# A change to a kernel

A Trainium2 kernel in raw Bass. Each change is traced through the code before it is run; then its result is given, and at the end why.

## The inputs

From the reference program:

~~~python
D_MODEL = 1024
BATCH = 1
SEQ = 512
DEPTH = 1
DEC_BATCH = 8
DEC_SEQ = 4
PAST_LEN = 1024
PAGE_SIZE = 128
MIX_WIDTH = D_MODEL
MLA_HEADS = 8
MLA_V_DIM = 64
MLA_NOPE_DIM = 64
MLA_ROPE_DIM = 32
MLA_Q_LORA = 256
MLA_KV_LORA = 128
MLA_WIDTH = MLA_HEADS * MLA_V_DIM
NSA_HEADS = 8
NSA_KV_HEADS = 2
NSA_HEAD_DIM = 64
NSA_GROUP = NSA_HEADS // NSA_KV_HEADS
NSA_WIDTH = NSA_HEADS * NSA_HEAD_DIM
NSA_KV_WIDTH = 2 * NSA_KV_HEADS * NSA_HEAD_DIM
CMP_BLOCK = 32
CMP_STRIDE = 16
SEL_BLOCK = 64
SEL_TOP_N = 16
WINDOW = 512
Q_BLOCK = 128
ROPE_THETA = 10000.0
RMS_EPS = 1e-6
LN_EPS = 1e-5
NEG_INF = -1e30
MLA_SCALE = (MLA_NOPE_DIM + MLA_ROPE_DIM) ** -0.5
NSA_SCALE = NSA_HEAD_DIM ** -0.5
ALPHA = (2 * DEPTH) ** 0.25
BETA = (8 * DEPTH) ** -0.25
IN_SPLITS = (MLA_Q_LORA, MLA_KV_LORA, MLA_ROPE_DIM, MLA_WIDTH, NSA_WIDTH, NSA_KV_WIDTH, NSA_KV_WIDTH, NSA_KV_WIDTH, 3 * NSA_HEADS, NSA_WIDTH)
kernel_name = 'hymba_mla_nsa_deepnorm_step'
~~~

The reference program's inputs, by name, type and shape:

~~~text
x_prompt: float32 [1, 512, 1024]
x_sample: float32 [8, 4, 1024]
cache_mla: float32 [1, 80, 128, 160]
cache_cmp_kv: float32 [1, 80, 128, 2, 2, 64]
cache_sel_kv: float32 [1, 80, 128, 2, 2, 64]
state_win_kv: float32 [1, 8, 512, 2, 2, 64]
page_table: int32 [8, 8]
w_in: float32 [1, 1024, 2744]
q_norm_g: float32 [1, 256]
w_uq: float32 [1, 256, 768]
kv_norm_g: float32 [1, 128]
w_uk: float32 [1, 128, 512]
w_uv: float32 [1, 128, 512]
cmp_pos_emb: float32 [1, 32, 2, 64]
cmp_w1: float32 [1, 2, 32, 64, 64]
cmp_b1: float32 [1, 2, 64]
cmp_w2: float32 [1, 2, 64, 64]
w_o: float32 [1, 1024, 1024]
ln_g: float32 [1, 1024]
ln_b: float32 [1, 1024]
~~~

## The kernel

This version passes the check below. Parts that the changes do not touch are left out, as marked.

~~~python
import math
from contextlib import ExitStack
import numpy as np
import concourse.bass as bass
from concourse import mybir
from concourse.alu_op_type import AluOpType as ALU
F32 = mybir.dt.float32
I32 = mybir.dt.int32
ACT = mybir.ActivationFunctionType
AX_X = mybir.AxisListType.X
P = 128
D_MODEL = 1024
SEQ = 512
DEC_B, DEC_T = 8, 4
PAST = 1024
PAGE = 128
PAGES = PAST // PAGE
NS_TOK = DEC_B * DEC_T
NTOK = SEQ + NS_TOK
PT = SEQ // P
NT = PT + 1
ST = PT
KC = D_MODEL // P
H = 8
G, HG = 2, 4
HD = 64
NOPE, ROPE, KVL, QL = 64, 32, 128, 256
QH = NOPE + ROPE
ROW = KVL + ROPE
MW = H * HD
KVW = 2 * G * HD
# ... lines 32 to 61 left out
def constants():
# ... lines 63 to 67 left out
    for t in range(NT):
        r = rows(t)
        pos = np.arange(r) + P * t if t < PT else PAST + np.arange(r) % DEC_T
# ... lines 71 to 85 left out
    for g in range(NG):
        s = np.arange(NS_TOK)
        b = GB * g + p // RB
        ok = (s[None, :] // DEC_T == b[:, None]) & (s[None, :] % DEC_T <= tok[:, None])
# ... lines 90 to 98 left out
class Uses:
    def __init__(self, n, bank0, steps, count):
        self.n, self.bank0, self.base, at = n, bank0, {}, 0
        for step in steps:
            if count(*step):
                self.base[step] = at
                at += count(*step)
    def at(self, *step, j=0):
        return self.base[step] + j
def weave(a, b):
    out, done, total = [], [0.0, 0.0], [sum(w for _, w in x) for x in (a, b)]
    at = [0, 0]
# ... lines 111 to 117 left out
KINDS = ("pcmp", "psel", "pwin", "pmla")
UNITS = ([(i, kind, h) for i in range(PT) for kind in KINDS[:3] for h in range(G if kind == "pcmp" else H)]
         + [(i, "pmla", h) for i in range(PT) for h in range(H)])
NU, N_NSA = len(UNITS), len(UNITS) - PT * H
BRANCHES = []
# ... lines 123 to 129 stand in the diff
BANKS_OF = {k: n // 4 for k, n in PAGES_OF.items()}
KEYS_T = {"mla": 4, "sel": 2, "win": 1}
def plan():
# ... lines 133 to 151 left out
    for t in range(NT):
        def chunks(k, half):
# ... lines 154 to 163 left out
    for n, x in enumerate(ITEMS):
# ... lines 165 to 183 left out
        if c:
            a, g = c
            mixed = body[:a]
# ... lines 187 to 208 left out
        i, kind, _ = UNITS[min(m, NU - 1)]
# ... lines 210 to 217 left out
    for m in range(N_NSA, NU + V_LAG):
        steps += slot(m)
        k, h = divmod(m - N_NSA, H)
        if h == 1 and k + 1 < PT:
            steps.append(("qup", k + 1))
        if h == 4 and k + 1 < PT:
            steps.append(("qh", k + 1))
        for n, m0 in OUT_AT.items():
            for d, kind in ((0, "mix"), (1, "out"), (2, "root"), (3, "norm_y")):
                if m - N_NSA == m0 + d:
                    steps.append((kind, n))
    steps += [(kind, NT - 1) for kind in ("mix", "out", "root", "norm_y")]
# ... lines 230 to 237 stand in the diff
def t_uses(kind, *a):
    if kind == "post":
        return 2 if a[0] == B_Q else 1
    if kind == "keys":
# ... lines 242 to 248 stand in the diff
def o_uses(kind, *a):
    return int(kind == "cmpout" or (kind == "pv" and a[0] != "win") or (kind == "pvalue" and spare_bank(*UNITS[a[0]])))
def v_uses(kind, *a):
    return int(kind == "pvalue" and UNITS[a[0]][2] == 0 and not spare_bank(*UNITS[a[0]]))
def build(nc, io):
    STEPS = plan()
# ... lines 255 to 260 stand in the diff
    LOADS = [(("sel", 0, 2), 5, None), (("sel", 0, 3), 6, None), (("sel", 0, 0), 4, ("mla", 0)),
             (("sel", 0, 1), 3, ("mla", 0)), (("win", 0, 0), 2, ("mla", 1)), (("win", 0, 1), 1, ("mla", 1)),
             (("sel", 1, 0), 0, ("mla", 1)), (("sel", 1, 1), 4, ("sel", 0)), (("sel", 1, 2), 3, ("sel", 0)),
# ... lines 264 to 272 left out
    with ExitStack() as ctx:
        def sb(name, parts, cols, dt=F32):
            return ctx.enter_context(nc.sbuf_tensor(name, [parts, cols], dt))
        def sem(name):
            return ctx.enter_context(nc.semaphore(name))
        psum = ctx.enter_context(nc.psum_tensor("psum", [P, 8, 512], F32))
        def bank_of(pool, u):
            return psum[:, pool.bank0 + u % pool.n, :]
# ... lines 281 to 283 left out
        wuk = sb("wuk", P, H * NOPE)
        wuv = sb("wuv", P, H * HD)
        w2 = sb("w2", HD, 2 * HD)
        b1 = sb("b1", HD, 2)
# ... lines 288 to 294 left out
        krT = sb("krT", QH, NTOK)
# ... lines 296 to 315 left out
        zs = zsil[:, :].rearrange("p (t n) -> p t n", t=NT)
# ... lines 317 to 347 left out
        hid = take(512, HD).rearrange("p (k g n) -> p k g n", k=2, g=G)
# ... lines 349 to 370 left out
        KT = take(4096, QH).rearrange("p (h n) -> p h n", h=H)
# ... lines 372 to 375 left out
        acc = bufA[:, 4896 - MW:4896]
        ezr = rtmp[:, :].rearrange("p (s n) -> p s n", s=2)
        otmp = rtmp[:, 512:1024]
# ... lines 379 to 393 left out
        biasv = take(2, HD)
        nmp = take(4 * H).rearrange("p (s h) -> p s h", s=4)
        lp = take(4 * H).rearrange("p (s h) -> p s h", s=4)
        coef = take(H)
# ... lines 398 to 404 stand in the diff
            eng.wait_ge(pool.full[u % pool.n], u // pool.n + 1)
        def wait_copied(eng, pool, u):
            eng.wait_ge(pool.free[u % pool.n], u // pool.n + 1)
        c_land = [sem(f"c_land{i}") for i in range(2)]
        m_land = [sem(f"m_land{i}") for i in range(DEC_B)]
        r_land = [sem(f"r_land{i}") for i in range(7)]
        sel_read = sem("sel_read")
        ident_in, const_in, page_in, wsmall_in, pos_in, wo_in, ln_in = (
            sem(n) for n in ("ident_in", "const_in", "page_in", "wsmall_in", "pos_in", "wo_in", "ln_in"))
        x_in = [sem(f"x_in{i}") for i in range(2)]
        w_in = [sem(f"w_in{i}") for i in range(2)]
        y_in = [sem(f"y_in{i}") for i in range(2)]
        y_out = [sem(f"y_out{i}") for i in range(2)]
        cmp_out, rows_out, win_copy, grow_out, grow_in = (
            sem(n) for n in ("cmp_out", "rows_out", "win_copy", "grow_out", "grow_in"))
        roped = sem("roped")
        sqrt_done = sem("sqrt_done")
        normed = sem("normed")
        z_recip = sem("z_recip")
        z_done = sem("z_done")
        gate_done = sem("gate_done")
        h_shift, h_exp, h_done = sem("h_shift"), sem("h_exp"), sem("h_done")
        q_roped = sem("q_roped")
        bd_ready = sem("bd_ready")
# ... lines 429 to 435 stand in the diff
        act_own, dve_own, pool_own = sem("act_own"), sem("dve_own"), sem("pool_own")
        def own(eng, s):
            count = [0]
            def f(ins):
                count[0] += 1
                ins.then_inc(s, 1)
                eng.wait_ge(s, count[0])
            return f
        def nchunks(t):
# ... lines 445 to 458 stand in the diff
            return [(j, cuts[j], cuts[j + 1]) for j in range(4)]
        def value_bank(i, kind):
            pool = O if spare_bank(i, kind) else V
            return pool, pool.at("pvalue", UNITS.index((i, kind, 0)))
        def z_of(b, t):
            r = rows(t)
            return (zs[0:r, t, 0:MW], zs[0:r, t, MW:]) if b == B_ZMLA else (zs[0:r, t, MW:], ezr[0:r, (t + 1) % 2])
# ... lines 466 to 478 left out
        def _(sp):
# ... lines 480 to 483 left out
            def load_w(b):
                if b >= 2:
                    wait_full(sp, A, A.at("proj", b - 2, NT - 1))
# ... lines 487 to 490 left out
                return sp.value_load(ptab[0:1, b * PAGES + k:b * PAGES + k + 1], min_val=0,
                                     max_val=io["cache_mla"].shape[1] - 1)
# ... lines 493 to 499 stand in the diff
                        "a b (c s) k g d -> (a b c) (s k g d)", s=CMP_S)).then_inc(c_land[t % 2], 16)
                    return
# ... lines 502 to 520 left out
            sp.dma_start(wuk[:, :], io["w_uk"][0]).then_inc(wsmall_in, 16)
# ... lines 522 to 532 left out
            with nc.allow_non_contiguous_dma(reason="128 values"):
                sp.dma_start(b1[:, :], io["cmp_b1"][0].rearrange("k e -> e k")).then_inc(wsmall_in, 16)
# ... lines 535 to 545 left out
            for t in range(NT):
                wait_copied(sp, A, A.at("proj", B_CMPSEL, t))
# ... lines 548 to 557 left out
            for t in range(NT):
                sp.wait_ge(normed, t + 1)
                sp.wait_ge(roped, t + 1)
                dst = io["p_mla"][0, 0, t * P:(t + 1) * P] if t < PT else io["s_mla"][0].rearrange("b t f -> (b t) f")
                sp.dma_start(dst, row3[0:rows(t), t, :]).then_inc(rows_out, 16)
            sp.wait_ge(gate_done, NT)
            with nc.allow_non_contiguous_dma(reason="768 values"):
                sp.dma_start(gdram.rearrange("b (t h) -> t b h", h=H),
# ... lines 566 to 575 stand in the diff
                r = rows(t)
                dst = (io["p_sel"][0, 0, t * P:(t + 1) * P] if t < PT
                       else io["s_sel"][0].rearrange("b t k g d -> (b t) k g d"))
                sp.dma_start(dst.rearrange("t k g d -> t (k g d)"), kv3[0:r, t, KVW:2 * KVW]).then_inc(rows_out, 16)
                if t < PT:
# ... lines 581 to 586 left out
            for what, k, last in LOADS:
                if last is None:
                    wait_full(sp, A, A.at("proj", B_ZNSA, NT - 1))
                elif last[0] == "sel":
                    sp.wait_ge(sel_read, last[1] + 1)
                else:
                    wait_full(sp, O, O.at("pv", *(("sel", last[1]) if last[0] == "win" else last)))
# ... lines 594 to 602 left out
            wait_full(sp, A, A.at("score", *ITEMS[-1], 0))
            sp.dma_start(lng, io["ln_g"][0].partition_broadcast(P)).then_inc(ln_in, 16)
            sp.dma_start(lnb, io["ln_b"][0].partition_broadcast(P)).then_inc(ln_in, 16)
            wait_full(sp, O, O.at("pv", "sel", NG - 1))
            sp.dma_start(wo, io["w_o"][0].rearrange("(c p) n -> p c n", p=P)).then_inc(wo_in, 16)
            wait_full(sp, T, T.at("onsa"))
# ... lines 609 to 621 left out
            sp.wait_ge(rows_out, 16 * (NT + 2 * PT + 1 + DEC_B))
        @block.tensor
        def _(pe):
            def claim(pool, u):
                if u >= pool.n:
                    pe.wait_ge(pool.free[u % pool.n], u // pool.n)
                return bank_of(pool, u)
            def turn(out, in_):
                return pe.transpose(out, in_, ident[0:in_.shape[0], 0:in_.shape[0]])
            def turn_x(t):
                pe.wait_ge(x_in[t % 2], 16 * (t // 2 + 1))
                r = rows(t)
                for j in range(2):
# ... lines 635 to 639 left out
                    ins.then_inc(T.full[u % T.n], 1)
            def project(b, t):
# ... lines 642 to 657 left out
                ins.then_inc(A.full[u % A.n], 1)
            def post(b, t):
                r = rows(t)
                if b == B_MLA:
# ... lines 662 to 668 left out
                    turn(bank[0:QH, 3 * r:4 * r], row3[0:r, t, ROW - QH:ROW]).then_inc(T.full[u % T.n], 1)
                elif b == B_Q:
                    for v, src in enumerate((qraw, qrot)):
                        if v == 0:
                            wait_copied(pe, A, A.at("proj", b, t))
# ... lines 674 to 679 left out
                        ins.then_inc(T.full[u % T.n], 1)
                else:
                    pe.wait_ge(roped, 3 * NT + t + 1)
                    u = T.at("post", b, t)
                    bank = claim(T, u)
                    turn(bank[:, 0:r], kv3[0:r, t, KVW:KVW + G * HD])
                    turn(bank[:, r:2 * r], kv3[0:r, t, 2 * KVW:2 * KVW + G * HD]).then_inc(T.full[u % T.n], 1)
            def turn_chunks(t, k, half):
                n = nchunks(t)
                if k == 0 and half == 0:
# ... lines 690 to 712 stand in the diff
                bank = claim(O, u)
                wk, wv = w2[:, 0:HD], w2[:, HD:2 * HD]
                for g in range(G):
                    pe.matmul(bank[g * HD:(g + 1) * HD, 0:n], wk, hid[:, 0, g, 0:n], start=True, stop=True)
                for g in range(G):
                    if t < PT:
                        for s in range(2):
                            o = P + (s * G + g) * HD
                            ins = pe.matmul(bank[0:CH, o:o + HD], hid[:, 1, g, s * CH:(s + 1) * CH], wv,
# ... lines 722 to 726 left out
                ins.then_inc(O.full[u % O.n], 1)
            def query_up(first, q, r, half):
# ... lines 729 to 733 left out
                ins.then_inc(S.full[u % S.n], 1)
# ... lines 735 to 740 left out
            def turn_keys(kind, g, b):
# ... lines 742 to 747 left out
                for j in range(KEYS_T[kind]):
# ... lines 749 to 759 left out
                    ins.then_inc(T.full[u % T.n], 1)
            def score(kind, g, b):
# ... lines 762 to 765 left out
                for j in range(BANKS_OF[kind]):
# ... lines 767 to 774 left out
                    if b == GB - 1:
                        ins.then_inc(A.full[u % A.n], 1)
            def score_new(kind, g):
                u = S.at("new", kind, g)
                cols, new = slice(g * P, (g + 1) * P), slice(SEQ, NTOK)
# ... lines 780 to 786 left out
                ins.then_inc(S.full[u % S.n], 1)
# ... lines 788 to 797 left out
            def weigh(kind, g):
# ... lines 799 to 803 left out
                if kind == "mla":
                    new, v = row3[0:NS_TOK, ST, 0:KVL], slice(0, KVL)
                else:
                    col = KVW if kind == "sel" else 2 * KVW
                    new, v = kv3[0:NS_TOK, ST, col + G * HD:col + KVW], slice(G * HD, KVW)
# ... lines 809 to 818 left out
                ins.then_inc(sel_read if kind == "sel" else O.full[u % O.n], 1)
            def scores(n):
# ... lines 821 to 824 left out
                if kind == "pcmp":
                    if h == 0 and i == 0:
                        wait_copied(pe, O, O.at("cmpout", NT - 1))
# ... lines 828 to 830 left out
                elif kind == "pmla":
                    if h == 0:
                        for j in range(2):
                            wait_copied(pe, T, T.at("qh", i, j=j))
                    if h == 0 and i == 0:
                        for j in range(HG):
                            wait_copied(pe, S, S.at("kup", j))
                        pe.wait_ge(key_rows, 2)
                    ins = pe.matmul(bank[:, 0:keys], QT[:, i % 2, h, :], KT[:, h, 0:keys], start=True, stop=True)
                else:
                    if h == 0 and i == 0:
                        pe.wait_ge(pad_ready, 1 + int(kind == "pwin"))
# ... lines 843 to 845 left out
                ins.then_inc(S.full[u % S.n], 1)
            def turn_p(n):
# ... lines 848 to 853 left out
                ins.then_inc(T.full[u % T.n], 1)
            def values(n):
# ... lines 856 to 858 left out
                wait_copied(pe, T, T.at("pturn", n))
# ... lines 860 to 862 left out
                else:
                    if kind == "pmla" and h == 0 and i == 0:
                        for t in range(PT):
                            wait_copied(pe, S, S.at("vup", t))
# ... lines 867 to 874 left out
                if n + 1 == NU or UNITS[n + 1][:2] != (i, kind):
                    ins.then_inc(pool.full[u % pool.n], 1)
            pe.wait_ge(ident_in, 16)
            for step in STEPS:
# ... lines 879 to 885 left out
                elif kind == "pos":
                    pe.wait_ge(const_in, 16)
                    pe.wait_ge(pos_in, 32)
                    u = T.at("pos")
                    bank = claim(T, u)
                    for k in range(2):
                        ins = turn(bank[:, 16 * k:16 * k + 16], peN[:, k * P:(k + 1) * P])
                    ins.then_inc(T.full[u % T.n], 1)
# ... lines 894 to 908 stand in the diff
                    hidden(*a)
                elif kind == "cmpout":
                    compress_out(*a)
                elif kind == "wuk":
                    u = T.at(*step)
                    bank = claim(T, u)
                    for c in range(4):
                        h = 4 * a[0] + c
                        ins = turn(bank[0:NOPE, c * P:(c + 1) * P], wuk[:, h * NOPE:(h + 1) * NOPE])
                    ins.then_inc(T.full[u % T.n], 1)
# ... lines 919 to 921 left out
                elif kind == "qhead":
# ... lines 923 to 927 left out
                    ins.then_inc(T.full[u % T.n], 1)
                elif kind == "qlat":
                    for j in range(2):
                        wait_copied(pe, T, T.at("wuk", j))
                    wait_copied(pe, T, T.at("qhead"))
# ... lines 933 to 937 left out
                    ins.then_inc(S.full[u % S.n], 1)
                elif kind == "keys":
                    turn_keys(*a)
                elif kind == "score":
                    if step == ("score", "mla", 0, 0):
                        wait_copied(pe, S, S.at("qlat"))
# ... lines 944 to 952 left out
                elif kind == "oturn":
                    wait_copied(pe, O, O.at("pv", *a))
                    u = T.at(*step)
                    turn(claim(T, u)[:, 0:P], orow).then_inc(T.full[u % T.n], 1)
                elif kind == "omla":
                    wait_copied(pe, T, T.at("oturn", "mla", NG - 1))
# ... lines 959 to 964 left out
                    ins.then_inc(S.full[u % S.n], 1)
                elif kind == "cscore":
# ... lines 967 to 974 left out
                    ins.then_inc(S.full[u % S.n], 1)
                elif kind == "cturn":
# ... lines 977 to 980 left out
                    turn(bank[0:CH, P:2 * P], Pc[:, CH:2 * CH]).then_inc(T.full[u % T.n], 1)
                elif kind == "imp0":
                    wait_copied(pe, T, T.at("cturn", a[0]))
                    u = S.at(*step)
                    pe.matmul(claim(S, u)[:, 0:SEL_TILES], PcT[:, 0, :], C("imap")[0:CH, :], start=True,
                              stop=True).then_inc(S.full[u % S.n], 1)
                elif kind == "imp1":
                    wait_copied(pe, S, S.at("imp0", a[0]))
                    u = S.at(*step)
                    pe.matmul(claim(S, u)[:, 0:SEL_TILES], C("headsum"), impr, start=True,
                              stop=True).then_inc(S.full[u % S.n], 1)
                elif kind == "onsa":
                    wait_copied(pe, T, T.at("oturn", "sel", NG - 1))
# ... lines 994 to 997 left out
                    ins.then_inc(T.full[u % T.n], 1)
                elif kind == "kup":
                    j = a[0]
                    u = S.at(*step)
                    pe.matmul(claim(S, u), wuk[:, j * P:(j + 1) * P], ckvT[:, 0:SEQ], start=True,
                              stop=True).then_inc(S.full[u % S.n], 1)
                elif kind == "vup":
                    t = a[0]
                    u = S.at(*step)
                    pe.matmul(claim(S, u), ckvT[:, t * P:(t + 1) * P], wuv[:, :], start=True,
                              stop=True).then_inc(S.full[u % S.n], 1)
# ... lines 1009 to 1011 left out
                elif kind == "qh":
                    pe.wait_ge(q_roped, a[0] + 2)
                    for half in range(2):
# ... lines 1015 to 1019 left out
                        ins.then_inc(T.full[u % T.n], 1)
                elif kind == "pscore":
                    scores(*a)
                elif kind == "pturn":
# ... lines 1024 to 1026 left out
                elif kind == "mix":
                    n, t = a[0], ORDER[a[0]]
                    r = rows(t)
                    if n == 0:
# ... lines 1031 to 1037 stand in the diff
                        for c in range(4):
                            ins = turn(bank[:, c * r:(c + 1) * r], zs[0:r, t, (4 * j + c) * P:(4 * j + c + 1) * P])
                        ins.then_inc(T.full[u % T.n], 1)
                elif kind == "out":
# ... lines 1042 to 1046 left out
                    if n == 0:
# ... lines 1048 to 1054 left out
                        ins.then_inc(S.full[u % S.n], 1)
                        continue
                    for half in range(2):
# ... lines 1058 to 1062 left out
                        ins.then_inc(S.full[u % S.n], 1)
        @block.scalar
        def _(act):
            ok = own(act, act_own)
            def arrive(pool, u):
                wait_full(act, pool, u)
                return bank_of(pool, u)
            def block_out(b, t):
# ... lines 1071 to 1078 left out
                if b == B_MLA:
# ... lines 1080 to 1084 left out
                    wait_copied(act, A, u)
# ... lines 1086 to 1126 left out
            def query_out(u, r, half):
                act.copy(qm[0:r, half * 4 * QH:(half + 1) * 4 * QH],
                         arrive(S, u)[0:r, 0:4 * QH]).then_inc(S.free[u % S.n], 1)
# ... lines 1130 to 1161 left out
            for step in STEPS:
# ... lines 1163 to 1168 left out
                    block_out(*a)
                elif kind == "chunks":
                    t, k, half = a
# ... lines 1172 to 1184 stand in the diff
                        query_out(S.at(*step) + half, NS_TOK, half)
                elif kind == "qlat":
                    u = S.at("qlat")
# ... lines 1188 to 1202 left out
                elif kind == "pv" and a[0] == "mla":
                    u = O.at(*step)
                    act.copy(orow, arrive(O, u)[:, 0:P]).then_inc(O.free[u % O.n], 1)
# ... lines 1206 to 1208 left out
                elif kind == "kup":
# ... lines 1210 to 1212 left out
                    act.copy(KT[0:NOPE, 2 * j + 1, :], bank[NOPE:P, :]).then_inc(S.free[u % S.n], 1)
# ... lines 1214 to 1216 left out
                elif kind == "qh":
                    u = T.at(*step, j=0)
                    act.copy(QT[:, a[0] % 2, 0:4, :],
                             arrive(T, u)[0:QH, :].rearrange("p (h n) -> p h n", h=4)).then_inc(T.free[u % T.n], 1)
# ... lines 1221 to 1230 left out
                elif kind == "root":
                    n, r = a[0], rows(ORDER[a[0]])
                    act.wait_ge(y_var, n + 1)
                    act.activation(lnr[0:r, n % 2:n % 2 + 1], bnag[0:r, n % 2, 1:2], ACT.Sqrt,
                                   bias=C("eps")[0:r, 1:2]).then_inc(y_sqrt, 1)
        @block.vector
        def _(dve):
            ok = own(dve, dve_own)
            def arrive(pool, u):
                wait_full(dve, pool, u)
                return bank_of(pool, u)
            def four(bank, n):
                return bank[:, 0:4 * n].rearrange("p (c n) -> p c n", c=4)
            def work_on(b, t):
                r = rows(t)
                u = A.at("proj", b, t)
                if b == B_MLA:
# ... lines 1248 to 1254 left out
                    dve.scalar_tensor_tensor(out=a[:, 0:QL], in0=a[:, 0:QL], scalar=rstd[0:r, t, 0:1],
                                             in1=gains[0:r, 0:QL], op0=ALU.mult, op1=ALU.mult).then_inc(normed, 1)
                elif b == B_WINGATE:
                    wait_copied(dve, A, u)
# ... lines 1259 to 1261 left out
            def post_out(b, t):
                r, c0 = rows(t), t * P
                u = T.at("post", b, t)
                if b == B_MLA:
# ... lines 1266 to 1268 left out
                    dve.tensor_copy(krT[NOPE:QH, c0:c0 + r], bank[NOPE:QH, 3 * r:4 * r]).then_inc(T.free[u % T.n], 1)
# ... lines 1270 to 1277 left out
            def compressed(t):
                u = O.at("cmpout", t)
                bank = arrive(O, u)
                if t < PT:
# ... lines 1282 to 1284 left out
                else:
                    ok(dve.memset(vcbd, 0.0))
                    dve.tensor_copy(kcT[:, SEQ:NTOK], bank[:, 0:CHP])
                    for hh in range(HG):
                        s = slice(hh * CHP, (hh + 1) * CHP)
                        ins = dve.tensor_copy(vcbd[s, :, hh * HD:(hh + 1) * HD],
# ... lines 1291 to 1298 stand in the diff
                dve.memset(hid[:, :, :, n - 1:n], 0.0)
                for k in range(2):
# ... lines 1301 to 1307 stand in the diff
                e, h = hez[:, :, :, 0:n], hid[:, :, :, 0:n]
                ok(dve.tensor_scalar(e, e, 1.0, None, ALU.add))
                ok(dve.reciprocal(e, e))
                dve.tensor_tensor(h, h, e, ALU.mult).then_inc(h_done, 1)
            def minimum(pool, u, out, src, mask, scale, least):
                dve.tensor_tensor_reduce(out, src, mask, -scale, CLAMP, ALU.add, ALU.min, least).then_inc(
                    pool.free[u % pool.n], 1)
            def newest(kind, g):
                u, at = S.at("new", kind, g), PAGES_OF[kind] * P
# ... lines 1317 to 1319 left out
            def minima(kind, g):
# ... lines 1321 to 1334 left out
                for j in range(n):
                    wait_copied(dve, A, A.at("score", kind, g, 0) + j)
                wait_copied(dve, S, S.at("new", kind, g))
# ... lines 1338 to 1406 left out
            def branch_out(i, kind):
# ... lines 1408 to 1411 left out
                pool, u = value_bank(i, kind)
                bank = heads(arrive(pool, u))
                ok(dve.tensor_scalar(coef, lp[:, k, :], 1e-30, None, ALU.max))
                ok(dve.reciprocal(coef, coef))
# ... lines 1416 to 1432 stand in the diff
                    u, r = T.at(*step, j=1), rows(a[0])
                    dve.tensor_copy(xT[:, 4:8, a[0] * P:a[0] * P + r], four(arrive(T, u), r)).then_inc(T.free[u % T.n], 1)
# ... lines 1435 to 1440 left out
                elif kind == "pos":
                    u = T.at("pos")
                    dve.tensor_copy(peT, arrive(T, u)[:, 0:32].rearrange("p (k n) -> p k n", k=2)).then_inc(
# ... lines 1444 to 1452 stand in the diff
                elif kind == "hid" and a[1] == 1:
                    hidden_sum(a[0])
                elif kind == "hsilu":
                    hidden_silu(a[0])
                elif kind == "zrecip":
                    wait_copied(dve, A, A.at("proj", *a))
                    e = z_of(*a)[1]
                    ok(dve.tensor_scalar(e, e, 1.0, None, ALU.add))
# ... lines 1461 to 1463 left out
                elif kind == "wuk":
                    u = T.at(*step)
                    dve.tensor_copy(wukT[:, a[0] * 512:(a[0] + 1) * 512], arrive(T, u)[0:NOPE, :]).then_inc(
# ... lines 1467 to 1487 left out
                elif kind == "pv" and a[0] == "win":
                    u = O.at("pv", "sel", a[1])
                    dve.tensor_copy(orow, arrive(O, u)[:, 0:P]).then_inc(O.free[u % O.n], 1)
                elif kind == "oturn" and a[0] == "sel":
                    nsa_out(a[1])
                elif kind == "omla":
                    u = S.at("omla")
                    zm = zs[0:NS_TOK, ST, 0:MW]
                    dve.tensor_tensor(zm, arrive(S, u)[0:NS_TOK, :], zm, ALU.mult).then_inc(S.free[u % S.n], 1)
                elif kind == "cscore":
# ... lines 1498 to 1500 left out
                    dve.tensor_scalar(cmin, cmin, 1.0, None, ALU.mult).then_inc(cp_min, 1)
                elif kind == "cnorm":
# ... lines 1503 to 1506 left out
                    dve.tensor_scalar(Pc[:, CH:], Pc[:, 0:CH], grow[:, 0, a[0]:a[0] + 1], None, ALU.mult).then_inc(cp_norm, 1)
# ... lines 1508 to 1511 left out
                elif kind in ("imp0", "imp1"):
                    u = S.at(*step)
                    dve.tensor_copy(impr if kind == "imp0" else impm, arrive(S, u)[:, 0:SEL_TILES]).then_inc(
                        S.free[u % S.n], 1)
                elif kind == "drop":
                    wait_copied(dve, S, S.at("imp1", a[0]))
# ... lines 1518 to 1528 left out
                elif kind == "qh":
                    u = T.at(*step, j=1)
                    dve.tensor_copy(QT[:, a[0] % 2, 4:8, :],
                                    arrive(T, u)[0:QH, :].rearrange("p (h n) -> p h n", h=4)).then_inc(T.free[u % T.n], 1)
# ... lines 1533 to 1543 left out
                elif kind == "out":
# ... lines 1545 to 1559 left out
                    for half in range(2 if n else 0):
                        u = S.at(*step, j=half)
                        yh = y[:, half * 512:(half + 1) * 512]
                        dve.scalar_tensor_tensor(out=yh, in0=yh, scalar=ALPHA, in1=arrive(S, u)[0:r, :],
                                                 op0=ALU.mult, op1=ALU.add).then_inc(S.free[u % S.n], 1)
# ... lines 1565 to 1567 left out
                elif kind == "norm_y":
# ... lines 1569 to 1576 left out
                    dve.scalar_tensor_tensor(out=y, in0=y, scalar=root, in1=lnb[0:r], op0=ALU.mult,
                                             op1=ALU.add).then_inc(y_done, 1)
        @block.gpsimd
        def _(pool):
            ok = own(pool, pool_own)
            def rope(out, x, r, n, d, t, table, done, value):
# ... lines 1583 to 1593 left out
                pool.tensor_tensor(out, ta, tb, ALU.add).then_inc(done, 1)
# ... lines 1595 to 1597 left out
            def silu(b, t):
# ... lines 1599 to 1601 left out
                pool.tensor_tensor(z, z, e, ALU.mult).then_inc(z_done, 1)
                pool.wait_ge(z_done, n)
            pool.wait_ge(const_in, 16)
            turns = 0
            for step in STEPS:
                if step[0] == "zrecip" and step[1:] != (B_ZNSA, NT - 1):
# ... lines 1608 to 1614 stand in the diff
                        s = slice(g * HD, (g + 1) * HD)
                        ins = pool.tensor_copy(padK[s, j, g, :], (selKT, winKT)[j][s, 0:SEQ])
                    ins.then_inc(pad_ready, 1)
# ... lines 1618 to 1623 left out
                wait_copied(pool, A, A.at("proj", b, t))
# ... lines 1625 to 1638 left out
            wait_full(pool, A, A.at("proj", B_ZNSA, NT - 1))
            ok(pool.memset(bufA[:, 0:2 * SR], 0.0))
            for dst, src in ((qnbd, qnT3), (qrbd, qrT3)):
                for g in range(G):
                    s = slice(g * HD, (g + 1) * HD)
                    ins = pool.tensor_copy(dst[s].rearrange("p (t h) -> p h t", h=H)[:, g * HG:(g + 1) * HG, :],
                                           src[s, :, SEQ:NTOK])
            ins.then_inc(bd_ready, 1)
            pool.wait_ge(bd_ready, 1)
            for half in range(2):
# ... lines 1649 to 1661 stand in the diff
                    rope_queries(P, step[1], step[1] + 2)
    return nc
    return nc
# ... lines 1665 to 1667 left out
_OUTS = [("y_prompt", (1, SEQ, D_MODEL)), ("y_sample", (DEC_B, DEC_T, D_MODEL)), ("p_mla", (1, 1, SEQ, ROW)),
         ("p_cmp", (1, 1, SEQ, 2, G, HD)), ("p_sel", (1, 1, SEQ, 2, G, HD)), ("p_win", (1, 1, SEQ, 2, G, HD)),
         ("s_mla", (1, DEC_B, DEC_T, ROW)), ("s_cmp", (1, DEC_B, DEC_T, 2, G, HD)),
         ("s_sel", (1, DEC_B, DEC_T, 2, G, HD)), ("s_win", (1, DEC_B, WIN, 2, G, HD))]
# ... lines 1672 to 1688 left out
~~~

## The check

Each version is built for the chip and then run in the instruction-level simulator with its race detector on. The run must end, and the outputs must be finite and agree with the reference within bounds. A version can fail by a data race, a semaphore race, a deadlock, NaN or inf, wrong values, a read of memory that it has not written, or a refusal by the build. The simulator fills memory that was never written with NaN and refuses most reads of bytes that still belong to an earlier tile. The race detector takes semaphore waits and drains, with what follows from them, as order. Queue order serves between TensorE's matmuls and transposes, except in the row-tile case below; on another engine it does not order a compute instruction's write after an earlier compute instruction's read, whatever the distance. It also counts as data races, when nothing orders them, two engines on one PSUM bank and 32-partition quadrant, reads included; two matmuls from different row tiles of one tiling mode into one bank and quadrant; and two Pool instructions in which different Q7 cores both read or both write the same 16 partitions, the cores being counted from each operand's start partition. A wait on an engine's compute instruction covers its earlier compute instructions. Most reads of SBUF or PSUM bytes last written under another tensor's name are refused, padding included.

## Change 1, to the kernel above

~~~diff
--- before.py
+++ after.py
@@ -123,7 +123,7 @@
 for _u in UNITS:
     if _u[:2] not in BRANCHES:
         BRANCHES.append(_u[:2])
-T_LAG, V_LAG = 2, 4
+T_LAG, V_LAG = 3, 5
 ORDER = [ST] + list(range(PT))
 ITEMS = [("mla", 0), ("mla", 1), ("sel", 0), ("win", 0), ("sel", 1), ("win", 1)]
 PAGES_OF = {"mla": PAGES, "sel": PAGES, "win": WIN // PAGE}
@@ -230,8 +230,8 @@
     return steps
 OUT_AT = {0: 12, 1: 18, 2: 24, 3: 30}
 def s_uses(kind, *a):
-    return {"bias": 1, "qup_s": 2, "qlat": 1, "omla": 1, "new": 1, "cscore": 1, "imp0": 1, "imp1": 1, "kup": 1,
-            "vup": 1, "qup": 2, "pscore": 1}.get(kind, 0) + (a[1] == 0 if kind == "hid" else 0) + (
+    return {"qup_s": 2, "qlat": 1, "omla": 1, "new": 1, "cscore": 1, "imp0": 1, "imp1": 1, "kup": 1,
+            "vup": 1, "qup": 2, "pscore": 1}.get(kind, 0) + (
                 1 + (a[0] > 0) if kind == "out" else 0)
 def a_uses(kind, *a):
     return 1 if kind == "proj" else BANKS_OF[a[0]] if kind == "score" and a[2] == 0 else 0
@@ -242,7 +242,7 @@
         return KEYS_T[a[0]]
     if kind == "probs":
         return PAGES_OF[a[0]] // 4 + 1
-    return {"x": 2, "pos": 1, "wuk": 1, "chunks": 2, "qhead": 1, "cturn": 1, "oturn": 1, "onsa": 1, "qh": 2, "pturn": 1,
+    return {"x": 2, "pos": 1, "wuk": 1, "qhead": 1, "cturn": 1, "oturn": 1, "onsa": 1, "qh": 2, "pturn": 1,
             "mix": 2}.get(kind, 0)
 def spare_bank(i, kind, h=0):
     return kind == "pmla" and i % 2 == 1 and h == 0
@@ -255,6 +255,8 @@
     A = Uses(2, 0, STEPS, a_uses)
     S = Uses(2, 2, STEPS, s_uses)
     T = Uses(2, 4, STEPS, t_uses)
+    K = Uses(2, 2, STEPS, lambda kind, *a: 2 if kind == "chunks" else 0)
+    B = Uses(1, 7, STEPS, lambda kind, *a: int(kind == "bias" or (kind == "hid" and a[1] == 0)))
     O = Uses(1, 6, STEPS, o_uses)
     V = Uses(1, 7, STEPS, v_uses)
     SLOT, SLOTS = 2048, 5
@@ -398,7 +400,7 @@
         bnst = take(12).rearrange("p (s n) -> p s n", s=2)
         bnag = take(4).rearrange("p (s n) -> p s n", s=2)
         lnr = take(2)
-        for pool, name in ((A, "a"), (S, "s"), (T, "t"), (O, "o"), (V, "v")):
+        for pool, name in ((A, "a"), (S, "s"), (T, "t"), (O, "o"), (V, "v"), (K, "c"), (B, "b")):
             pool.full = [sem(f"{name}_full{i}") for i in range(pool.n)]
             pool.free = [sem(f"{name}_free{i}") for i in range(pool.n)]
         def wait_full(eng, pool, u):
@@ -429,7 +431,9 @@
         pad_ready = sem("pad_ready")
         sp_min, sp_exp, sp_norm = sem("sp_min"), sem("sp_exp"), sem("sp_norm")
         cp_min, cp_exp, cp_norm = sem("cp_min"), sem("cp_exp"), sem("cp_norm")
-        mixed = sem("mixed")
+        summed = sem("summed")
+        mixed_n = sem("mixed_n")
+        mixed_m = sem("mixed_m")
         key_rows = sem("key_rows")
         p_exp = sem("p_exp")
         y_var, y_sqrt, y_done = sem("y_var"), sem("y_sqrt"), sem("y_done")
@@ -445,14 +449,14 @@
             return P if t < PT else CHP
         def chunks_out(copy, eng, t, k, j):
             n = nchunks(t)
-            u = T.at("chunks", t, k, j // 2, j=j % 2)
-            wait_full(eng, T, u)
-            bank = bank_of(T, u)[:, 0:4 * n].rearrange("p (c z n) -> p c z n", c=2, z=2)
+            u = K.at("chunks", t, k, j // 2, j=j % 2)
+            wait_full(eng, K, u)
+            bank = bank_of(K, u)[:, 0:4 * n].rearrange("p (c z n) -> p c z n", c=2, z=2)
             for g in range(G):
                 for z in range(2):
                     ins = copy(chT[z * HD:(z + 1) * HD, k, g, 2 * j:2 * j + 2, 0:n],
                                bank[g * HD:(g + 1) * HD, :, z, :])
-            ins.then_inc(T.free[u % T.n], 1)
+            ins.then_inc(K.free[u % K.n], 1)
         def parts(b):
             w = BLK[b][1]
             cuts = [0, HD, 2 * HD, 3 * HD, w] if b == B_WINGATE else [j * w // 4 for j in range(5)]
@@ -493,7 +497,7 @@
             def load_chunks(t):
                 dst = ring[:, t % 2 * 2 * SLOT:(t % 2 + 1) * 2 * SLOT]
                 if t >= 2:
-                    wait_full(sp, T, T.at("chunks", t - 2, 1, 1, j=1))
+                    wait_full(sp, K, K.at("chunks", t - 2, 1, 1, j=1))
                 if t == PT:
                     sp.wait_ge(cmp_out, 16 * NT)
                     sp.dma_start(dst[0:CHP, :], io["p_cmp"].rearrange(
@@ -566,10 +570,10 @@
                              gate3[0:NS_TOK, ST, :].rearrange("p (b h) -> p b h", b=3)).then_inc(grow_out, 16)
                 sp.wait_ge(grow_out, 16)
                 sp.dma_start(grow, gdram.rearrange("b (g p) -> p b g", p=P)).then_inc(grow_in, 16)
-            wait_full(sp, T, T.at("chunks", PT - 1, 1, 1, j=1))
+            wait_full(sp, K, K.at("chunks", PT - 1, 1, 1, j=1))
             for b in range(1, DEC_B):
                 if b == GB:
-                    wait_full(sp, T, T.at("chunks", PT, 1, 1, j=1))
+                    wait_full(sp, K, K.at("chunks", PT, 1, 1, j=1))
                 load_pages(mla_pages(b), m_land[b], b, io["cache_mla"][0])
             for t in range(NT):
                 sp.wait_ge(roped, 3 * NT + t + 1)
@@ -690,23 +694,23 @@
                     pe.wait_ge(c_land[t % 2], 16 * (2 * PAGES * (t // 2) + (2 * PAGES if t < PT else 1)))
                 src = ring[0:n, t % 2 * 2 * SLOT:(t % 2 + 1) * 2 * SLOT].rearrange("p (s k f) -> p s k f", k=2, f=G * HD)
                 for j in (2 * half, 2 * half + 1):
-                    u = T.at("chunks", t, k, half, j=j % 2)
-                    bank = claim(T, u)
+                    u = K.at("chunks", t, k, half, j=j % 2)
+                    bank = claim(K, u)
                     for c in range(4):
                         ins = turn(bank[:, c * n:(c + 1) * n], src[:, 4 * j + c, k, :])
-                    ins.then_inc(T.full[u % T.n], 1)
+                    ins.then_inc(K.full[u % K.n], 1)
             def hidden(t, k):
                 n = nchunks(t)
-                u = S.at("hid", t, 0)
-                bank = claim(S, u) if k == 0 else bank_of(S, u)
+                u = B.at("hid", t, 0)
+                bank = claim(B, u) if k == 0 else bank_of(B, u)
                 for j in range(4):
-                    wait_copied(pe, T, T.at("chunks", t, k, j // 2, j=j % 2))
+                    wait_copied(pe, K, K.at("chunks", t, k, j // 2, j=j % 2))
                 out = bank.rearrange("p (k g n) -> p k g n", k=2, g=G)[:, k, :, 0:n]
                 for c in range(8):
                     ins = pe.matmul(out, w1[:, k, c, :, :].rearrange("p r e -> p (r e)"), chT[:, k, :, c, 0:n],
                                     start=(c == 0), stop=(c == 7))
                 if k == 1:
-                    ins.then_inc(S.full[u % S.n], 1)
+                    ins.then_inc(B.full[u % B.n], 1)
             def compress_out(t):
                 pe.wait_ge(h_done, t + 1)
                 n, u = nchunks(t), O.at("cmpout", t)
@@ -894,15 +898,15 @@
                 elif kind == "bias":
                     pe.wait_ge(wsmall_in, 16 * 11)
                     wait_copied(pe, T, T.at("pos"))
-                    u = S.at("bias")
-                    bank = claim(S, u)
+                    u = B.at("bias")
+                    bank = claim(B, u)
                     for k in range(2):
                         for r in range(2):
                             for c in range(8):
                                 ins = pe.matmul(bank[0:HD, k:k + 1], w1[:, k, c, r, :],
                                                 peT[:, k, 8 * r + c:8 * r + c + 1],
                                                 start=(r == 0 and c == 0), stop=(r == 1 and c == 7))
-                    ins.then_inc(S.full[u % S.n], 1)
+                    ins.then_inc(B.full[u % B.n], 1)
                 elif kind == "chunks":
                     turn_chunks(*a)
                 elif kind == "hid":
@@ -1031,7 +1035,8 @@
                         wait_copied(pe, S, S.at("omla"))
                         wait_copied(pe, T, T.at("onsa"))
                     else:
-                        pe.wait_ge(mixed, PT + n)
+                        pe.wait_ge(mixed_n, n)
+                        pe.wait_ge(mixed_m, n)
                     for j in range(2):
                         u = T.at(*step, j=j)
                         bank = claim(T, u)
@@ -1172,13 +1177,13 @@
                     chunks_out(act.copy, act, t, k, 2 * half)
                 elif kind == "hid" and a[1] == 1:
                     t, n = a[0], nchunks(a[0])
-                    bh = arrive(S, S.at("hid", t, 0))[HD:P, :].rearrange("p (k g n) -> p k g n", k=2, g=G)
+                    bh = arrive(B, B.at("hid", t, 0))[HD:P, :].rearrange("p (k g n) -> p k g n", k=2, g=G)
                     if t >= 1:
-                        wait_copied(act, S, S.at("hid", t - 1, 0))
+                        wait_copied(act, B, B.at("hid", t - 1, 0))
                     act.copy(hsh[:, :, :, 0:n - 1], bh[:, :, :, 1:n]).then_inc(h_shift, 1)
                 elif kind == "hexp":
                     t, n = a[0], nchunks(a[0])
-                    wait_copied(act, S, S.at("hid", t, 0))
+                    wait_copied(act, B, B.at("hid", t, 0))
                     act.activation(hez[:, :, :, 0:n], hid[:, :, :, 0:n], ACT.Exp, scale=-1.0).then_inc(h_exp, 1)
                 elif kind == "qup_s":
                     for half in range(2):
@@ -1291,8 +1296,8 @@
                                               bank[s, P:2 * P].rearrange("p (g d) -> p g d", g=G))
                 ins.then_inc(O.free[u % O.n], 1)
             def hidden_sum(t):
-                n, u = nchunks(t), S.at("hid", t, 0)
-                bank = arrive(S, u)[0:HD, :].rearrange("p (k g n) -> p k g n", k=2, g=G)
+                n, u = nchunks(t), B.at("hid", t, 0)
+                bank = arrive(B, u)[0:HD, :].rearrange("p (k g n) -> p k g n", k=2, g=G)
                 dve.wait_ge(h_shift, t + 1)
                 if t >= 1:
                     wait_full(dve, O, O.at("cmpout", t - 1))
@@ -1301,7 +1306,7 @@
                     ins = dve.scalar_tensor_tensor(out=hid[:, k, :, 0:n - 1], in0=bank[:, k, :, 0:n - 1],
                                                    scalar=biasv[:, k:k + 1], in1=hsh[:, k, :, 0:n - 1],
                                                    op0=ALU.add, op1=ALU.add)
-                ins.then_inc(S.free[u % S.n], 1)
+                ins.then_inc(B.free[u % B.n], 1)
             def hidden_silu(t):
                 n = nchunks(t)
                 dve.wait_ge(h_exp, t + 1)
@@ -1416,17 +1421,17 @@
                 if kind != "pmla":
                     ok(dve.tensor_tensor(coef, coef, gate3[:, i, b * H:(b + 1) * H], ALU.mult))
                 dst = acc if kind == "pcmp" else otmp
+                sums = m - (m + 2) // 3 if kind != "pmla" else 2 * PT
+                if kind == "pcmp" and i:
+                    dve.wait_ge(mixed_n, i)
+                elif sums:
+                    dve.wait_ge(summed, sums)
                 dve.tensor_tensor(heads(dst), bank, coef.unsqueeze(2).broadcast_to([P, H, HD]), ALU.mult).then_inc(
                     pool.free[u % pool.n], 1)
-                wait_copied(dve, pool, u)
-                if kind in ("psel", "pwin"):
-                    ok(dve.tensor_tensor(acc, acc, otmp, ALU.add))
-                if kind == "pwin":
-                    z = zs[:, i, MW:]
-                    dve.tensor_tensor(z, z, acc, ALU.mult).then_inc(mixed, 1)
                 if kind == "pmla":
+                    wait_copied(dve, pool, u)
                     z = zs[:, i, 0:MW]
-                    dve.tensor_tensor(z, z, otmp, ALU.mult).then_inc(mixed, 1)
+                    dve.tensor_tensor(z, z, otmp, ALU.mult).then_inc(mixed_m, 1)
             for step in STEPS:
                 kind, a = step[0], step[1:]
                 if kind == "x":
@@ -1444,9 +1449,9 @@
                         T.free[u % T.n], 1)
                 elif kind == "bias":
                     dve.wait_ge(const_in, 16)
-                    u = S.at("bias")
-                    dve.tensor_tensor(biasv, arrive(S, u)[0:HD, 0:2], b1[:, :], ALU.add).then_inc(S.free[u % S.n], 1)
-                    wait_copied(dve, S, u)
+                    u = B.at("bias")
+                    dve.tensor_tensor(biasv, arrive(B, u)[0:HD, 0:2], b1[:, :], ALU.add).then_inc(B.free[u % B.n], 1)
+                    wait_copied(dve, B, u)
                 elif kind == "chunks":
                     t, k, half = a
                     chunks_out(dve.tensor_copy, dve, t, k, 2 * half + 1)
@@ -1608,7 +1613,7 @@
                     silu(*step[1:])
                 if step[0] == "pad":
                     j = step[1]
-                    wait_full(pool, S, S.at("hid", NT - 1, 0))
+                    wait_full(pool, B, B.at("hid", NT - 1, 0))
                     ok(pool.memset(padK[:, j], 0.0))
                     wait_copied(pool, T, T.at("post", B_WINGATE, NT - 1))
                     for g in range(G):
@@ -1649,13 +1654,25 @@
                 wait_copied(pool, S, S.at("qup_s") + half)
             rope_queries(NS_TOK, ST, 1)
             silu(B_ZNSA, NT - 1)
-            for j in range(2):
-                wait_full(pool, S, S.at("kup", 2 * j))
-                for h in range(4 * j, 4 * j + 4):
-                    ins = pool.tensor_copy(KT[NOPE:QH, h, :], krT[NOPE:QH, 0:SEQ])
-                ins.then_inc(key_rows, 1)
-                pool.wait_ge(key_rows, j + 1)
             for step in STEPS:
+                if step[0] == "branch" and step[2] in ("psel", "pwin"):
+                    i, kind = step[1:]
+                    bank, u = value_bank(i, kind)
+                    wait_copied(pool, bank, u)
+                    n = 2 * i + 1 + int(kind == "pwin")
+                    pool.tensor_tensor(acc, acc, otmp, ALU.add).then_inc(summed, 1)
+                    pool.wait_ge(summed, n)
+                    if kind == "pwin":
+                        z = zs[:, i, MW:]
+                        pool.tensor_tensor(z, z, acc, ALU.mult).then_inc(mixed_n, 1)
+                        pool.wait_ge(mixed_n, i + 1)
+                if step[0] == "kup" and step[1] % 2 == 0:
+                    j = step[1] // 2
+                    wait_full(pool, S, S.at(*step))
+                    for h in range(4 * j, 4 * j + 4):
+                        ins = pool.tensor_copy(KT[NOPE:QH, h, :], krT[NOPE:QH, 0:SEQ])
+                    ins.then_inc(key_rows, 1)
+                    pool.wait_ge(key_rows, j + 1)
                 if step[0] == "qup":
                     for half in range(2):
                         wait_copied(pool, S, S.at(*step) + half)
~~~

### Trace

1. Hunks in order.
 - `T_LAG, V_LAG` go from 2, 4 to 3, 5.
 - `s_uses` loses `bias` and `hid`; `t_uses` loses `chunks`.
 - New pools: `K = Uses(2, 2, ...)` on banks 2 and 3 (the S banks), and `B = Uses(1, 7, ...)` on bank 7 (the V bank). Each gets full and free semaphores.
 - `mixed` becomes `summed`, `mixed_n`, `mixed_m`.
 - `chunks_out`, `load_chunks`, SP's page waits and `turn_chunks` move from T to K.
 - `hidden`, `bias`, the Act shift and exp, `hidden_sum` and the pad wait move from S to B.
 - PE `mix` waits on `mixed_n` and `mixed_m`.
 - `branch_out` gives the `acc` sum and the NSA multiply into `zs` to Pool, with DVE waits on `summed` or `mixed_n`.
 - Pool does the key-row copies at their `kup` steps.

2. K indices. Each `("chunks", t, k, half)` takes 2 uses, so its base is even: j=0 is bank 2 and j=1 is bank 3. Trip t=0,k=0: half 0 gives u=0,1; half 1 gives u=2,3. The claim of u=2 waits `free[0] >= 1`. Act frees slot 0 (`chunks_out(act.copy, ..., 2 * half)`) and DVE slot 1 (`2 * half + 1`). Last trip t=4,k=1,half=1: u=38,39, full to 20. Each semaphore has one incrementing engine. SP waits for j=1, the later turn on PE, and a wait covers PE's earlier instructions. The `chT` rewrite still waits for a PE turn of the new chunk, as before. The counts close.

3. Does K collide with S on banks 2 and 3? `claim(S, 0)` and `claim(S, 1)` wait for nothing. Every `hidden(t, k)` does `wait_copied(pe, K, ...)` for all four banks of that t,k. After `hid(4, 1)`, PE has therefore observed every K read by Act and DVE, and later S writes are ordered. The remaining S uses are `qup_s`, `qlat`, `new`, `cscore` and later work. The `chunks` helper stands inside the first `for t in range(NT)` of `plan`, ahead of the ITEMS loop. The exact place of `qup_s` against the last `hid` is left out. Items, selection and prompt scores come later in the visible structure, so only `qup_s` and `qlat` carry this residual risk.

4. B on bank 7. bias is u=0, and hid of t=0..4 is u=1..5. `hid(0,0)` waits `free[0] >= 1`, given by the `biasv` add. `hid(t,0)` waits for `hidden_sum(t-1)`, which itself waits for `h_shift`, so both bank readers are done. k=0 and k=1 occupy different columns, and group 0 stops before group 1 starts. The pad wait is `full >= 6`, reached at `hid(4,1)`.
 Can a single slot deadlock? `hidden_sum(t)` waits for `cmpout(t-1)` on PE. A cycle would need `cmpout(t-1)` to come after `hid(t+1,0)`, more than one tile late. The plan lines are left out; a loop over t makes that unlikely.

5. B against V. The first V use, `pvalue` of unit 0, claims without a wait. Before it, `scores` for `pcmp` does `wait_copied(pe, O, O.at("cmpout", NT - 1))`, and `compress_out(4)` waits `h_done >= 5`. `h_done` follows `hidden_sum(4)` on DVE, which followed `h_shift`. Both readers of bank 7 are covered.

6. Branch sums, taking m as the branch number (its definition is left out): `m - (m + 2) // 3` gives 0,0,1,2,2,3 for m=0..5. Sums completed before each branch are 0,0,1,2,2,3. For m=11, pwin of i=3, it gives 7, which is psel 3's sum. pmla waits 8. Pool's own n is `2*i+1` for psel and `2*i+2` for pwin, ending at 8. The counts agree.

7. Memory order of `acc` and `otmp`. DVE pcmp writes `acc`; DVE psel writes `otmp` and frees V; Pool waits for that free, which covers the earlier `acc` write too. Pool adds, increments `summed` and waits for it. DVE pwin rewrites `otmp` only after `summed >= 1`. Pool adds again, waits, multiplies `z`, increments `mixed_n` and waits. DVE pcmp at i=1 rewrites `acc` after `mixed_n >= 1`. psel at i=1 rewrites `otmp` after `summed >= 2`. All Pool operands are SBUF tensors on the same partitions. PSUM is not touched by Pool, in line with the Trainium skill's PSUM page.

8. The DVE wait after the bank multiply is removed for the NSA kinds. That multiply reads `coef`, and the next branch starts with `ok(dve.tensor_scalar(coef, ...))`. Is this an unordered write after a read on DVE? Before that write comes `arrive(pool, u)` for the next branch. V has one slot, so PE's first value matmul of that branch waited for `V.free` from the previous multiply. `V.full` to DVE thus carries the order. The pwin 3 to pmla 0 passage also uses V. Where pmla uses O (odd i), `wait_copied` is retained. Between pmla branches, the `ok` waits on the `coef` instructions cover the earlier read of `otmp` before it is rewritten. This closes.

9. mix n>=1 reads tile i=n-1: it needs pwin i, hence `mixed_n >= n`, and pmla i, hence `mixed_m >= n`. With lag 5, pmla block n-1 ends its values at offset 8n-1+5: 12, 20, 28 for n=1,2,3. `OUT_AT` places those mixes at 18, 24, 30, and the fourth follows the loop, whose end `NU + V_LAG` grows with the lag. No wait runs ahead of its step.

10. Other effects of the lag. pturn to pvalue stays 2 slots apart, so the turned-probability buffers see the same distance. pscore to pturn grows to 3; the probability buffer count and Act's wait are left out. A rotating buffer guarded by a wait on its pturn would merely wait. Should S be released only by the exp and only two buffers exist, `qup` claiming both S slots could stall; the printed lines do not show this. `QT[(k+1)%2]` is refilled at offset 8k+4, after the last score of block k-1 at 8k-1. `lp` has four branch slots, and V's free passes through PE well before slot reuse.

11. Key rows. `kup` 0 and 2 give j=0 and 1, heads 0..3 and 4..7, `key_rows` 1 and 2, as before. Pool now walks branch, kup and qup in step order. Its waits name Act, DVE or PE work of that same step, and DVE's waits on Pool name earlier branch steps. No backward edge appears. PE's `key_rows >= 2` is at pmla unit 0, which needs both kup steps ahead of it, as its existing kup waits already do.

12. Weighing: no printed line fails. The riskiest new access is S writing banks 2 and 3 after K without a claim. It is closed by `wait_copied(pe, K, ...)` in `hidden`, provided `qup_s` follows the last `hid`. Next is the `coef` rewrite, closed by V's single slot. The forecast is a pass, with a PSUM or buffer race in the omitted plan lines, or a stall from the longer lag, as the remaining chance.

Verdict before the run: it passes the check (chance of passing: 71 in 100).

### Result

The version passed the check.

## Why change 1 passed

A near version failed with a semaphore race:

~~~text
SemaphoreRace: DVE (I-7766) increments semaphore 179:mixed from 4 to 5 and is not ordered after Pool (I-8249)'s wait for it >= 4, which can be met by Pool (I-8246) (incremented it to 4) and also by this update: on hardware the wait may pass after either.
~~~

From that version to this one:

~~~diff
--- before.py
+++ after.py
@@ -433,5 +433,6 @@
         cp_min, cp_exp, cp_norm = sem("cp_min"), sem("cp_exp"), sem("cp_norm")
         summed = sem("summed")
-        mixed = sem("mixed")
+        mixed_n = sem("mixed_n")
+        mixed_m = sem("mixed_m")
         key_rows = sem("key_rows")
         p_exp = sem("p_exp")
@@ -1035,5 +1036,6 @@
                         wait_copied(pe, T, T.at("onsa"))
                     else:
-                        pe.wait_ge(mixed, PT + n)
+                        pe.wait_ge(mixed_n, n)
+                        pe.wait_ge(mixed_m, n)
                     for j in range(2):
                         u = T.at(*step, j=j)
@@ -1422,5 +1424,5 @@
                 sums = m - (m + 2) // 3 if kind != "pmla" else 2 * PT
                 if kind == "pcmp" and i:
-                    dve.wait_ge(mixed, i)
+                    dve.wait_ge(mixed_n, i)
                 elif sums:
                     dve.wait_ge(summed, sums)
@@ -1430,5 +1432,5 @@
                     wait_copied(dve, pool, u)
                     z = zs[:, i, 0:MW]
-                    dve.tensor_tensor(z, z, otmp, ALU.mult).then_inc(mixed, 1)
+                    dve.tensor_tensor(z, z, otmp, ALU.mult).then_inc(mixed_m, 1)
             for step in STEPS:
                 kind, a = step[0], step[1:]
@@ -1663,6 +1665,6 @@
                     if kind == "pwin":
                         z = zs[:, i, MW:]
-                        pool.tensor_tensor(z, z, acc, ALU.mult).then_inc(mixed, 1)
-                        pool.wait_ge(mixed, i + 1)
+                        pool.tensor_tensor(z, z, acc, ALU.mult).then_inc(mixed_n, 1)
+                        pool.wait_ge(mixed_n, i + 1)
                 if step[0] == "kup" and step[1] % 2 == 0:
                     j = step[1] // 2
~~~

The easiest place to break was the count of finished products in `zs`. The change moves the NSA multiply to Pool, while the pmla multiply stays on DVE. This version gives each engine its own semaphore: Pool's `.then_inc(mixed_n, 1)` and DVE's `.then_inc(mixed_m, 1)`.

The near version had both increment `mixed`. Pool's fourth increment (I-8246) is followed by `pool.wait_ge(mixed, i + 1)`, the wait for >= 4 (I-8249). DVE's I-7766 is likely the first pmla multiply. Of Pool's work, the printed lines of its branch wait only for `summed` >= 8, which Pool's last `acc` add gives before Pool's multiply. Nothing orders DVE's increment after Pool's wait or after Pool's fourth increment, so either could meet it. On a chip that wait could then pass before Pool's own multiply completes (not run).

The deciding rule lies behind the message: an increment that the wait does not count, but that can meet it in place of one that it counts, must be ordered after that wait or after the increments that the wait counts; it races when it is ordered after neither. In the kernel before the change both increments came from DVE, and PE waited for the joint total `PT + n`. Now PE waits for `mixed_n` and `mixed_m` at n each, and DVE's pcmp rewrite of `acc` waits for `mixed_n` >= i.

The trace in hindsight. The forecast was right. Steps 6, 7 and 9 decided it: `summed` goes to 8, `mixed_n` and `mixed_m` to 4 each, and every reader of `acc`, `otmp` and `zs` waits for the right count. The trace checked for a single incrementing engine only on the K semaphores, in step 2. It never said why `mixed` had to be split, which is the near version's fault. Steps 3 and 4 rest on left-out plan lines, step 6 on the unseen definition of `m`, step 8 on the unseen claim in `values`, and step 10 on unseen probability buffers. The run settles in the simulator the doubts over `qup_s` after `hid`, a stall of the single B slot and the longer lag; it settles nothing about the chip.

To carry over. When part of a counted job moves to another engine, list who increments each semaphore and, for every wait on it, check that the other engine's increments which the wait does not count are ordered after that wait or after the increments it counts, or are counted on a semaphore of their own.
